# Conditioned transformer block: causal sigmoid attention, pooled mean branch, gated feed-forward

A Trainium2 kernel in Tile, and a series of changes to it. Each change is traced through the code, then its result is given.

Weights and tokens are split into a high and a low float32r part, and `mm3` forms each product with three TensorE matmuls into one PSUM bank. `pieces` computes the q, k and u chunks per 512-token block: q and k go to DRAM through `store_qk`, while `pool_ops` turns u into windowed means less u itself, which land in `mtd`. Attention walks `units` of head, query block and key block, takes keys, values and queries from slotted tiles through `kv` and `qts`, and weaves the remaining chunk work in through `fill`. The feed-forward then combines seven block products per matrix, and `down` finishes each row block with a norm, a gain and the residual. A tile keeps its slot or bank until every traced access to it is done, and generated semaphores order reads after writes across engines and DMA queues.

## The inputs

The reference program's inputs, by name, type and shape:

~~~text
x: float32 [1, 2048, 1024]
c: float32 [1, 1024]
w_cond: float32 [1, 1024, 6144]
b_cond: float32 [1, 6144]
g_mix_pre: float32 [1, 1024]
g_mix_post: float32 [1, 1024]
w_in: float32 [1, 1024, 2048]
w_pool: float32 [1, 4, 128, 128]
pool_scale: float32 [1, 512]
w_out: float32 [1, 1024, 1024]
g_ffn_pre: float32 [1, 1024]
g_ffn_post: float32 [1, 1024]
w_gate: float32 [1, 1024, 2816]
w_up: float32 [1, 1024, 2816]
w_down: float32 [1, 2816, 1024]
~~~

## The kernel

This version passes the check below. Parts that the changes do not touch are left out, as marked.

~~~python
import itertools
from contextlib import ExitStack
import concourse.bass as bass
import concourse.tile as tile
from concourse import mybir
from concourse.masks import make_identity
from concourse._compat import with_exitstack
F32 = mybir.dt.float32
F32R = mybir.dt.float32r
AF = mybir.ActivationFunctionType
ALU = mybir.AluOpType
ET = mybir.EngineType
PSUM = bass.MemoryType.PSUM
DRAM = bass.MemoryType.DRAM
P = 128
S = 2048
D = 1024
KC = D // P
HK = KC // 2
HEADS = 8
DH = 64
SBW = 512
NG = 4
DFF = 2816
NF = DFF // P
TB = 512
NTB = S // TB
NT = S // P
EPS = 1e-6
LAG = 2
OFF = 7
PRB = 6
FT = {"tr": 4, "gs": 3, "u4": 1, "gf": 1, "sr": 4, "s": 6, "u2": 2, "w320": 1, "u3": 2, "w321": 1, "p1": 1, "cu": 2}
PAIRS, HELD = 6, 4
HELD_AT = (20, 12)
RB = PAIRS - 1
LOAD_AT = (-20, -8)
SPLIT_AT = ((-14, -11, -8, -5), (-8, -6, -4, -2))
@with_exitstack
def block_kernel(ctx, tc, x, c, w_cond, b_cond, g_mix_pre, g_mix_post, w_in, w_pool,
# ... lines 41 to 46 left out
    w_pool = w_pool[0]
    def raw(ap):
        return ap.bitcast(F32)
    def split(hi, lo, src, low=nc.vector):
        nc.scalar.copy(hi, src)
        low.tensor_tensor(lo, src, raw(hi), ALU.subtract)
    def rows(w):
        return w.rearrange("(kc p) n -> p kc n", p=P)
    def mm3(ps, terms, first=True, last=True):
        n = len(terms)
        for i, ((lh, ll), (rh, rl)) in enumerate(terms):
            nc.tensor.matmul(ps, lh, rh, start=first and i == 0, stop=False)
            nc.tensor.matmul(ps, lh, rl, start=False, stop=False)
            nc.tensor.matmul(ps, ll, rh, start=False, stop=last and i == n - 1)
    def open_pool(stack, name, bufs=1, side=None):
        kw = {"side": side} if side else {}
        return stack.enter_context(tc.tile_pool(name=name, bufs=bufs, reuse_waits="tile", **kw))
    dram = ctx.enter_context(tc.tile_pool(name="dram", bufs=1, space=DRAM))
    const = ctx.enter_context(tc.tile_pool(name="const", bufs=1))
    def dt(name, shape):
        return dram.tile(shape, F32, tag=name, name=name)
# ... lines 68 to 73 left out
    h2d = [dt(f"h2d{i}", [P, KC, P]) for i in range(NT)]
    ga = [{n: dt(f"ga{sb}{n}", [P, NF // 2, TB]) for n in ("a11", "a12", "s1", "s2", "s3", "s4", "a22")} for sb in range(2)]
    f0d = [dt(f"f0d{i}", [P, TB]) for i in range(NT // 2)]
    lated = {n: [dt(f"late{n}{i}", [P, 4, P]) for i in range(4)] for n in ("t1", "t4")}
# ... lines 78 to 81 left out
    ident = const.tile([P, P], F32, tag="ident", name="ident")
    make_identity(nc, ident)
    mhalf = const.tile([P, 1], F32, tag="mhalf", name="mhalf")
    nc.vector.memset(mhalf, -0.5)
    sumsq = const.tile([P, 2 * KC], F32, tag="sumsq", name="sumsq")
    mods = {n: const.tile([P, KC], F32, tag=n, name=n) for n in ("af", "bf")}
    mods["am"], mods["bm"] = sumsq[:, 0:KC], sumsq[:, KC:]
    fx = None
    def ft(tag, name, shape=(P, TB)):
        return fx.tile(list(shape), F32, tag=tag, bufs=FT[tag], name=name)
    def rstd_of(pool, ss, name):
        v = pool.tile([P, 1], F32, tag="rs_v", bufs=2, name=f"{name}_v")
        nc.vector.tensor_scalar(v, ss, 1.0 / D, EPS, ALU.mult, ALU.add)
        r = pool.tile([P, 1], F32, tag="rs_r", bufs=4, name=f"{name}_r")
        nc.gpsimd.tensor_tensor(r, v, mhalf, ALU.pow)
        return r
    def modulated_t(pool, new_ps, xs, a, b, name):
        for half in range(2):
# ... lines 100 to 103 left out
            h32 = ft("tr", f"{name}_h{half}", (P, 4, P)) if pool is fx else pool.tile([P, 4, P], F32, tag="h32", bufs=4, name=f"{name}_h{half}")
# ... lines 105 to 116 left out
    psp = ctx.enter_context(tc.tile_pool(name="ps1", bufs=2, space=PSUM, reuse_waits="tile"))
# ... lines 118 to 120 left out
    def psum(tag, bufs, name):
        return psp.tile([P, TB], F32, tag=tag, bufs=bufs, name=name)
    turn = [0]
    def mm_ps(name, alone=False):
        turn[0] += 1
        return z_ps(name) if turn[0] % 2 and not alone else mm_only(name)
    def bank_cycle(*tags):
        tags = itertools.cycle(tags)
        return lambda name: psum(next(tags), 1, name)
    z_ps, t_ps, av_ps, mm_only = bank_cycle("z0", "z1", "z2"), bank_cycle("w0", "w1"), bank_cycle("a0", "a1"), bank_cycle("mm")
    ones = c1.tile([P, P], F32, tag="ones", name="ones")
    nc.vector.memset(ones, 1.0)
    ones_r = c1.tile([P, P], F32R, tag="ones_r", name="ones_r")
    nc.vector.tensor_copy(ones_r, ones)
    zero = c1.tile([P, 1], F32, tag="zero", name="zero")
    nc.vector.memset(zero, 0.0)
    rcnt = c1.tile([P, 16], F32, tag="rcnt", name="rcnt")
    for j in range(16):
        nc.gpsimd.memset(rcnt[:, j:j + 1], 1.0 / (j + 1))
    colv = c1.tile([P, 68], F32, tag="colv", name="colv")
    cs = c1.tile([P, KC], F32, tag="cs", name="cs")
    halo = [c1.tile([P, 16], F32, tag=f"halo{g}", name=f"halo{g}") for g in range(NG)]
    hts = ExitStack()
    wsp = open_pool(hts, "wsp", bufs=2, side="right")
    ha = open_pool(hts, "ha", side="right")
    hb = open_pool(hts, "hb", side="right")
    pro = ExitStack()
    hc = open_pool(pro, "hc", side="right")
    tokp = open_pool(pro, "tok", bufs=2, side="right")
    condst = ExitStack()
    cond = open_pool(condst, "cond", bufs=2, side="right")
    ht = {}
    lows = []
    c_sb = cond.tile([P, KC], F32, tag="c", bufs=1, name="c_sb")
    nc.sync.dma_start(c_sb, c[0].rearrange("(p kc) -> p kc", p=P))
    vrows = cond.tile([P, P], F32, tag="vrows", bufs=1, name="vrows")
# ... lines 157 to 160 left out
    nc.scalar.activation(cs, c_sb, AF.Sigmoid)
    nc.vector.tensor_tensor(cs, cs, c_sb, ALU.mult)
    tv = t_ps("tv")
    nc.tensor.transpose(tv[:, 0:68], vrows[0:68, :], ident[0:68, 0:68])
    nc.vector.tensor_copy(colv, tv[:, 0:68])
    wc_rows = w_cond.rearrange("(p kc) n -> p kc n", p=P)
    def cond_load(part, kc, wc):
        nc.sync.dma_start(wc, wc_rows[:, kc, part * D:(part + 1) * D])
        return wc
# ... lines 170 to 174 left out
    def new_wc(name):
        return cond.tile([P, D], F32, tag="wc", bufs=4, name=name)
    def new_acc(part):
        return cond.tile([P, D], F32, tag="acc", bufs=2, name=f"acc{part}")
    def column_part(acc, part, dst):
        ps = t_ps(f"cp{part}")
        for kc in range(KC):
            nc.tensor.matmul(ps[:, kc:kc + 1], acc[:, kc * P:(kc + 1) * P], ones[:, 0:1],
                             start=True, stop=True)
        nc.vector.tensor_tensor(dst, ps[:, 0:KC], colv[:, part * KC:(part + 1) * KC], ALU.add)
    def plus_one_times(dst, g0):
        nc.vector.scalar_tensor_tensor(dst, dst, 1.0, colv[:, g0:g0 + KC], ALU.add, ALU.mult)
    def gate_part(acc, part, g_post, dst):
        hi, lo = (tokp.tile([P, D], F32R, tag=tag, name=f"gs{part}{tag}") for tag in ("xt", "xs"))
# ... lines 189 to 202 left out
    def bias_load(part):
        gate_bias[part] = b = cond.tile([1, D], F32, tag="brow", bufs=1, name=f"br{part}")
        nc.sync.dma_start(b, b_cond[0:1, part * D:(part + 1) * D])
# ... lines 206 to 248 left out
    def normed_rows(tb, j, xs=None):
        t0 = tb * TB + j * P
        xt = tokp.tile([P, D], F32, tag="xt", name=f"xt{tb}_{j}")
        ss = tokp.tile([P, 1], F32, tag="ss", name=f"ss{tb}_{j}")
        if xs is None:
            xs = tokp.tile([P, D], F32, tag="xs", name=f"xs{tb}_{j}")
# ... lines 255 to 263 left out
        return xs
    def tokens(tb, k, cols=slice(0, TB)):
        if tb == 1:
            both = ht[1][k // HK]
            return both[:, 0, k % HK, cols], both[:, 1, k % HK, cols]
        return ht[tb][0][:, k, cols], ht[tb][1][:, k, cols]
    def new_tokens(tb):
        pool = {0: ha, 2: hb, 3: ha}[tb]
        ht[tb] = (pool.tile([P, KC, TB], F32R, tag="hi", name=f"hth{tb}"),
                  pool.tile([P, KC, TB], F32R, tag="lo", name=f"htl{tb}"))
    def put_tokens(tb, j, xs):
        hi, lo = ht[tb]
        cols = slice(j * P, (j + 1) * P)
        for kcs, h32 in modulated_t(tokp, t_ps, xs, mods["am"], mods["bm"], f"x{tb}_{j}"):
            eng = nc.gpsimd if kcs.start == 0 else nc.vector
            def low(h=hi[:, kcs, cols], l=lo[:, kcs, cols], src=h32, eng=eng):
                nc.scalar.copy(h, src)
                eng.tensor_tensor(l, src, raw(h), ALU.subtract)
# ... lines 282 to 285 left out
        if j == 3:
            lows.pop(0)()
    def token_ops(tb):
        new_tokens(tb)
        xs = normed_rows(tb, 0)
        yield
        for j in range(4):
            nxt = normed_rows(tb, j + 1) if j < 3 else None
            yield from put_tokens(tb, j, xs)
            xs = nxt
    def store_qk(tb, ps, dst, name):
        pool, tag, bufs = (tokp, "e", 2) if tb < 2 else (wst, "e", 1)
        both = pool.tile([P, 2, TB], F32R, tag=tag, bufs=bufs, name=f"{name}_{tb}")
        split(both[:, 0], both[:, 1], ps)
        nc.sync.dma_start(dst[tb].rearrange("l p t -> p l t"), raw(both))
        stored.add((name[0], int(name[1]), tb))
    def pool_ops(tb, ps, g):
        win = 2 << g
        u = up.tile([P, 16 + TB], F32, tag="u", name=f"u{g}_{tb}")
        m = None
        if tb > 1:
            m = up.tile([P, TB], F32, tag="um", name=f"um{g}_{tb}")
        def take():
            if m is None:
                nc.scalar.copy(u[:, 16:], ps)
            else:
                nc.scalar.mul(u[:, 16:], ps, 1.0 / win)
                nc.scalar.copy(m, ps)
            if tb == 2:
                nc.scalar.mul(u[:, 0:16], halo[g], 1.0 / win)
            else:
                nc.gpsimd.tensor_copy(u[:, 0:16], halo[g])
            nc.gpsimd.tensor_copy(halo[g], u[:, TB:TB + 16])
        yield take
        prev, step, ahead, n = u, 1, 1, 0
        while step < win:
            cur = up.tile([P, 16 + TB], F32, tag=f"us{n % 2}", name=f"us{g}_{tb}_{step}")
            yield lambda: (nc.gpsimd if attending else nc.vector).tensor_tensor(cur[:, ahead:], prev[:, ahead:],
                                                  prev[:, ahead - step:16 + TB - step], ALU.add)
            prev, step, ahead, n = cur, 2 * step, ahead + 2 * step, n + 1
        if m is None:
            m = up.tile([P, TB], F32, tag="um", name=f"um{g}_{tb}")
        def mean():
            if tb > 1:
                nc.gpsimd.tensor_tensor(m, prev[:, 16:], m, ALU.subtract)
                nc.sync.dma_start(mtd[tb][4 + g], m)
                return
            nc.vector.scalar_tensor_tensor(m, prev[:, 16:], 1.0 / win, u[:, 16:], ALU.mult, ALU.subtract)
            if tb == 0:
                first = up.tile([P, 16], F32, tag="uf", name=f"uf{g}")
                nc.vector.tensor_tensor(first[:, 0:win], prev[:, 16:16 + win], rcnt[:, 0:win], ALU.mult)
                nc.vector.tensor_tensor(m[:, 0:win], first[:, 0:win], u[:, 16:16 + win], ALU.subtract)
            nc.sync.dma_start(mtd[tb][4 + g], m)
        yield mean
    small, urgent = [], []
    stored = set()
    attending = False
    def run_small():
        if urgent:
            urgent.pop(0)()
        elif small:
            op = next(small[0], None)
            if op is None:
                small.pop(0)
                run_small()
            else:
                op()
    base = {"q": 0, "k": SBW, "u": 3 * SBW}
    def chunk_load(chunk, th, pair=None):
        kind, m = chunk
        nm = f"w{kind}{m}_{th}"
        w32 = wst.tile([P, KC, P], F32, tag="w32", name=f"{nm}_32")
        n0 = base[kind] + m * P
        nc.sync.dma_start(w32, rows(w_in)[:, :, n0:n0 + P])
        return (w32, *(pair or (wsp.tile([P, KC, P], F32R, tag="wh", name=f"{nm}_h"),
                                wsp.tile([P, KC, P], F32R, tag="wl", name=f"{nm}_l"))))
    def chunk_split(c, part):
        ks = slice(2 * part, 2 * part + 2)
        split(c[1][:, ks, :], c[2][:, ks, :], c[0][:, ks, :], nc.gpsimd)
    def pieces(th, chunks, tasks, loaded):
        loaded = dict(enumerate(loaded))
        todo = {}
        for n in {n: 0 for n, _ in tasks if n not in loaded}:
            at = KC * [n for n, _ in tasks].index(n)
            todo.setdefault(at + LOAD_AT[th], []).append((n, None))
            for part in range(4):
                todo.setdefault(at + SPLIT_AT[th][part], []).append((n, part))
        for at in sorted(at for at in todo if at < 0):
            for n, part in todo[at]:
                loaded[n] = chunk_load(chunks[n], th)
        for i, (n, tb) in enumerate(tasks):
            kind, m = chunks[n]
            ps = mm_ps(f"{kind}{m}_{tb}", attending)
            for k in range(KC):
                if k == 0 and th and todo.get(KC * i, [(0, 0)])[0][1] is None:
                    loaded[todo[KC * i][0][0]] = chunk_load(chunks[todo[KC * i][0][0]], th)
                    todo[KC * i].pop(0)
                w = loaded[n]
                mm3(ps, [((w[1][:, k, :], w[2][:, k, :]), tokens(tb, k))],
                    first=k == 0, last=k == KC - 1)
                for c, part in todo.get(KC * i + k, ()):
                    if part is None:
                        loaded[c] = chunk_load(chunks[c], th)
                    else:
                        chunk_split(loaded[c], part)
                if k == KC - 1:
                    take_chunk(chunks[n], tb, ps)
                if not attending:
                    run_small()
                elif urgent:
                    urgent.pop(0)()
                yield
            if th == 1:
                yield
    def take_chunk(chunk, tb, ps):
# ... lines 401 to 405 left out
        else:
            urgent.append(lambda: store_qk(tb, ps, (qd if kind == "q" else kd)[m], f"{kind}{m}"))
    def v_pieces(wvs, pool):
        for tb in (1, 0, 2, 3):
            for j in range(4):
                ps = mm_ps(f"v{tb}_{j}")
                cols = slice(j * P, (j + 1) * P)
                for k in range(KC):
                    mm3(ps, [(tokens(tb, k, cols), (wvs[0][:, k, :], wvs[1][:, k, :]))],
                        first=k == 0, last=k == KC - 1)
                    if k == KC - 1:
                        urgent.append(lambda a=(tb, j, ps, pool): store_v(*a))
                    run_small()
                    yield
    def store_v(tb, j, ps, pool):
        ve = tokp.tile([P, HEADS, 2, DH], F32R, tag="e", bufs=2, name=f"ve{tb}_{j}")
        split(ve[:, :, 0, :], ve[:, :, 1, :], ps.rearrange("p (h d) -> p h d", d=DH))
        nc.sync.dma_start(vd[tb][j * P:(j + 1) * P], raw(ve.rearrange("p h l d -> p h (l d)")))
    def drain_small():
        while small or urgent:
            run_small()
    def weave(main, sides):
        done = [0] * len(sides)
        for n, _ in enumerate(main):
            for i, (ops, first, every) in enumerate(sides):
                if n >= first + done[i] * every:
                    done[i] += 1
                    next(ops, None)
        for ops, _, _ in sides:
            for _ in ops:
                pass
    chunks = [("q", 0), ("k", 0), ("q", 1), ("u", 0), ("k", 1), ("u", 1), ("q", 2), ("u", 2), ("k", 2),
              ("u", 3), ("q", 3), ("k", 3)]
    early = [hb.tile([P, 4, D], F32, tag=tag, name=f"early_{tag}") for tag in ("hi", "lo")]
# ... lines 440 to 442 left out
    turned = hc.tile([P, KC, TB], F32, tag="hi", name="turned")
    wcs = hc.tile([P, 4, 2, TB], F32, tag="lo", name="wcs")
    loaded = []
    def row_load(tb, j):
        t0 = tb * TB + j * P
        nc.sync.dma_start(early[tb][:, j, :], xf[t0:t0 + P, :])
        return early[tb][:, j, :]
# ... lines 450 to 454 left out
    row = cond.tile([1, TB], F32, tag="brow", bufs=1, name="am_row")
    acc1 = cond.tile([P, D], F32, tag="acc", bufs=2, name="acc1")
# ... lines 457 to 471 left out
    def sums_load(half, pair):
        two = wcs[:, pair]
        wc = cond.tile([P, 2, TB], F32, tag="wc", bufs=4, name=f"wc1_{half}_{pair}")
# ... lines 475 to 506 left out
    def modulate(tb, kc, src):
        hi, lo = tokens(tb, kc)
        a, b = mods["am"][:, kc:kc + 1], mods["bm"][:, kc:kc + 1]
        h32 = tokp.tile([P, TB], F32, tag="h32", bufs=4, name=f"h{tb}_{kc}")
# ... lines 511 to 513 left out
    def modulate0(*ks):
        for kc in ks:
            modulate(0, kc, turned[:, kc, :])
# ... lines 517 to 545 left out
    loaded.append(chunk_load(chunks[2], 0, [tokp.tile([P, KC, P], F32R, tag="xs", name=f"third{n}") for n in "hl"]))
    coming += [sums_load(1, pair) for pair in range(2, 4)]
    ht[1] = [hb.tile([P, 2, HK, TB], F32R, tag="hi", name="ht1a")]
# ... lines 549 to 591 left out
    ht[1].append(hc.tile([P, 2, HK, TB], F32R, tag="lo", name="ht1b"))
    loaded.append(chunk_load(chunks[3], 0, [tokp.tile([P, KC, P], F32R, tag="xt", name=f"fourth{n}") for n in "hl"]))
# ... lines 594 to 599 left out
    spare = hc.tile([P, 4, D], F32, tag="hi", name="spare")
# ... lines 601 to 611 left out
    def v_weight_ops():
# ... lines 613 to 616 left out
        wvs.extend((pool, pool.tile([P, KC, SBW], F32R, tag="wvh", bufs=1, name="wvh"),
                    pool.tile([P, KC, SBW], F32R, tag="wvl", bufs=1, name="wvl")))
# ... lines 619 to 630 left out
    def pool_map_ops():
        pool = wvs[0]
        p32 = spare[:, 0].rearrange("p (k n) -> p k n", k=KC)
        nc.sync.dma_start(p32[:, 0:NG], w_pool.rearrange("g p n -> p g n"))
        yield
        for g in range(NG):
            wp.append([pool.tile([P, P], F32R, tag=f"wp{n}{g}", bufs=1, name=f"wp{n}{g}") for n in "hl"])
            pt = t_ps(f"wpt{g}")
            nc.tensor.transpose(pt[:, 0:P], p32[:, g], ident)
            nc.vector.tensor_scalar_mul(p32[:, g], pt[:, 0:P], colv[:, 64 + g:65 + g])
            yield
            split(*wp[g], p32[:, g])
            yield
    def out_weight_ops():
        w32 = hc.tile([P, KC, TB], F32, tag="hi", name="wo32")
        parts = hc.tile([P, 2, 4, TB], F32R, tag="lo", name="wo_parts")
        jobs = [(k, half) for k in (4, 5, 6, 7, 0, 1, 2, 3) for half in range(2)]
        def load(i):
            k, half = jobs[i]
            nc.sync.dma_start(w32[:, i % KC], w_out[k * P:(k + 1) * P, half * TB:(half + 1) * TB])
        def store(i):
            k, half = jobs[i]
            for l in range(2):
                nc.sync.dma_start(wod[k][l][:, half * TB:(half + 1) * TB], raw(parts[:, l, i % 4]))
        for i in range(4):
            load(i)
        for _ in range(6):
            yield
        pss = {}
        for i in range(len(jobs) + 1):
            if i < len(jobs):
                split(parts[:, 0, i % 4], parts[:, 1, i % 4], w32[:, i % KC], (nc.gpsimd, nc.vector)[i % 2])
                if jobs[i][0] < 4:
                    store(i)
            if i + 4 < len(jobs):
                load(i + 4)
            yield
            if i in pss:
                split(parts[:, 0, (i - 2) % 4], parts[:, 1, (i - 2) % 4], pss[i])
                store(i - 2)
                yield
            if i and jobs[i - 1][0] >= 4:
                pss[i + 1] = av_ps(f"wf{i}")
                mm3(pss[i + 1], [(wp[jobs[i - 1][0] - 4], (parts[:, 0, (i - 1) % 4], parts[:, 1, (i - 1) % 4]))])
                yield
    wp = []
    first_filler = chunk_load(("q", 0), 1)
    def first_filler_ops():
        for part in range(4):
            chunk_split(first_filler, part)
            yield
    weave(v_pieces(wvs[1:], wvs[0]), [(token_ops(2), 30, 3), (token_ops(3), 62, 3), (pool_map_ops(), 2, 2), (out_weight_ops(), 34, 2), (first_filler_ops(), 20, 4)])
    drain_small()
    pro.close()
    att = open_pool(ph1, "att", bufs=2)
    qkp = open_pool(ph1, "qk", bufs=2)
    kv = {}
    def block_loads(h, tb):
        hp, j = h // 2, h % 2
        r = slice(j * DH, (j + 1) * DH)
        kt = qkp.tile([P, TB], F32R, tag="kt", bufs=6, name=f"kt{h}_{tb}")
        vt = att.tile([P, 4, P], F32R, tag="vt", bufs=6, name=f"vt{h}_{tb}")
        kv[h, tb] = kt, vt
        qt = qkp.tile([P, 2, TB], F32R, tag="qt", name=f"qt{h}_{tb}")
        for l in range(2):
            half = slice(l * DH, (l + 1) * DH)
            nc.sync.dma_start(raw(qt[half]), qd[hp][tb][:, r, :].rearrange("l d t -> d l t"))
            nc.sync.dma_start(raw(kt[half]), kd[hp][tb][l, r, :])
        nc.sync.dma_start(raw(vt), vd[tb][:, h, :].rearrange("(b p) e -> p b e", p=P))
        return qt
    qts, carries, avs, wss = {}, {}, {}, {}
    scans = []
    def weights_step(u, i):
        h, tb, sc = u
        diag = sc == tb
        kt, qt = kv[h, sc][0], qts[h, tb]
        L = (i + 1) * P if diag else TB
        nm = f"{h}_{tb}_{sc}_{i}"
        z = z_ps(f"z{nm}")
        keys = kt[:, 0:L]
        nc.tensor.matmul(z[:, 0:L], qt[:, 0, i * P:(i + 1) * P], keys, start=True, stop=False)
        nc.tensor.matmul(z[:, 0:L], qt[:, 1, i * P:(i + 1) * P], keys, start=False, stop=True)
        sg = att.tile([P, TB], F32, tag="sg", bufs=5, name=f"sg{nm}")
        nc.scalar.activation(sg[:, 0:L], z[:, 0:L], AF.Sigmoid, scale=0.125)
        pr = att.tile([P, TB + 1], F32, tag="pr", bufs=PRB, name=f"pr{nm}")
        nc.scalar.activation(pr[:, 0:L], z[:, 0:L], AF.Sigmoid, scale=-0.125)
        scans.append((u, i, pr, sg, L, nm))
    def scan_step(u, i, pr, sg, L, nm):
# ... lines 719 to 727 left out
        if u[2]:
            carries[i] = att.tile([P, 1], F32, tag=f"carry{i}", bufs=2, name=f"carry{nm}")
            nc.gpsimd.tensor_copy(carries[i], pr[:, 0:1])
        w = att.tile([P, TB], F32, tag="w", bufs=OFF + 4, name=f"w{nm}")
        nc.gpsimd.tensor_tensor(w[:, 0:L], sg[:, 0:L], pr[:, 1:L + 1], ALU.mult)
        wss.setdefault(u, []).append(w)
    def turn_step(u, b):
# ... lines 735 to 741 left out
        wh = att.tile([P, TB], F32R, tag="wth", bufs=4, name=f"wth{nm}")
        wl = att.tile([P, TB], F32R, tag="wtl", bufs=4, name=f"wtl{nm}")
        split(wh[:, lo0:], wl[:, lo0:], wt[:, lo0:])
        return wh, wl, lo0
    def values_step(u, b, wh, wl, lo0):
# ... lines 747 to 752 left out
        av = avs[h, tb]
        vb = kv[h, sc][1][:, b, :]
        nc.tensor.matmul(av[:, lo0:], vb, wh[:, lo0:], start=first, stop=False)
        nc.tensor.matmul(av[:, lo0:], vb, wl[:, lo0:], start=False, stop=last)
        if last:
            end = (h, tb) == (HEADS - 1, NTB - 1)
            o1 = (up if end else wsp).tile([P, TB], F32, tag="um" if end else "o1", bufs=1, name=f"o1_{h}_{tb}")
            nc.scalar.copy(o1, av)
            for part, dst in enumerate((mtd, mld)):
                (nc.scalar if end else nc.sync).dma_start(dst[tb][hp, j * DH:(j + 1) * DH, :], o1[part * DH:(part + 1) * DH])
    def unit_loads(u):
        h, tb, sc = u
        if sc == tb:
            assert tb < 2 or {("q", h // 2, tb), ("k", h // 2, tb)} <= stored
            qts[h, tb] = block_loads(h, tb)
    chunks = []
    for hp in range(4):
        chunks += [("q", hp), ("k", hp)]
        chunks += [("u", g) for g in {1: (0,), 2: (1,), 3: (2, 3)}.get(hp, ())]
    def fillers():
        yield from pieces(1, chunks, tasks, [first_filler])
        while urgent:
            urgent.pop(0)()
    tasks = [(n, tb) for n in range(len(chunks) - 2) for tb in (2, 3)]
    tasks += [(n, tb) for tb in (2, 3) for n in (len(chunks) - 2, len(chunks) - 1)]
    fill = fillers()
    N_PIECES = 9 * 2 * len(chunks) + 1
    units = [(h, tb, sc) for h in range(HEADS) for tb in range(NTB) for sc in range(tb, -1, -1)]
    area = [2.5 if tb == sc else 4.0 for _, tb, sc in units]
    wo, wo_next = [], 0
    HB_FREE = N_PIECES - 18
    END = 79
    START = 34
    POOL_EVERY = 2
    for _ in range(START):
        next(fill)
    taken = START
    attending = True
    begin = psum("z2", 1, "begin")
    nc.vector.memset(begin, 0.0)
    nc.vector.tensor_copy(begin[:, TB - P:], ident)
    z_ps, t_ps, av_ps, mm_only = bank_cycle(*('z0', 'z1')), bank_cycle(*('w0', 'w1', 'a1')), bank_cycle(*('a0',)), bank_cycle(*('mm',))
    steps = [(u, i) for u in units for i in range(4)]
    def wo_load():
        nonlocal wo_next
# ... lines 798 to 800 left out
    SEQUENCE = [sb * NT // 2 + half * 4 + i for sb in range(2) for i in range(4) for half in range(2)]
    mixed = {}
    f_ps = bank_cycle("z0", "z1", "z2", "mm", "w0", "w1", "a0", "a1")
    def mix_load(T):
        tb, cols = T // 4, slice((T % 4) * P, (T % 4 + 1) * P)
        m32 = (wst if T in SEQUENCE[:2] else op0).tile([P, KC, P], F32, tag="w32", name=f"m32_{T}")
        nc.sync.dma_start(m32, mtd[tb][:, :, cols].rearrange("k p t -> p k t"))
        if T in SEQUENCE[:2]:
            if not l32s:
                both = wst.tile([P, 2, TB], F32R, tag="e", bufs=1, name="l32s")
                l32s.extend(raw(both[:, n]).rearrange("p (k t) -> p k t", k=HK) for n in range(2))
            l32 = l32s.pop(0)
        else:
            l32 = wsp.tile([P, HK, P], F32, tag="o1", bufs=1, name=f"l32_{T}")
        nc.sync.dma_start(l32, mld[tb][:, :, cols].rearrange("k p t -> p k t"))
        return T, m32, l32
    def mix_add(T, m32, l32):
        nc.gpsimd.tensor_tensor(m32[:, 0:HK], m32[:, 0:HK], l32, ALU.add)
        return T, m32
    def mix_split(T, m32):
        mh = wsp.tile([P, KC, P], F32R, tag="wh", name=f"mh_{T}")
        ml = wsp.tile([P, KC, P], F32R, tag="wl", name=f"ml_{T}")
# ... lines 823 to 836 left out
    FIRST_LOADS = (len(steps) - 14, len(steps) - 10)
    FIRST_SPLITS = (len(steps) - 3, len(steps) + 2)
    FIRST_ADDS = (len(steps) - 6, len(steps) - 1)
    PER_STEP = 3
# ... lines 841 to 849 left out
    for n in range(len(steps) + OFF):
        late_values = len(waiting) > LAG and waiting[0][0][1] == waiting[0][0][2] and waiting[0][1] == 0
        if len(waiting) > LAG and not late_values:
            values_step(*waiting.pop(0))
        if n < len(steps):
# ... lines 855 to 873 left out
        for pool, here in ((hb, not wo and taken >= HB_FREE), (ha, len(wo) == 4 and fill is None)):
            if here:
                hi, lo = (pool.tile([P, 4, D], F32R, tag=tag, name=f"wo_{pool.name}{tag}")
# ... lines 877 to 896 left out
    SBT = S // 2
    NTS = SBT // P
    HF = NF // 2
    used = [0]
    def operand(name):
        used[0] += 1
        pool = fx if fx is not None and used[0] % (RB + 1) == 0 else ring
        return [pool.tile([P, TB], F32R, tag=f"w{n}", bufs=1 if pool is fx else RB, name=f"{name}_{n}") for n in "hl"]
    def new_ops(pool, sb, names):
        return {n: (pool.tile([P, HK, TB], F32R, tag=f"{n}h", bufs=1, name=f"{n}h{sb}"),
                    pool.tile([P, HK, TB], F32R, tag=f"{n}l", bufs=1, name=f"{n}l{sb}")) for n in names}
    EARLY = ("b11", "b21", "t2", "t3")
    LATE = ("t1", "t4", "b22")
    def put(ops, n, cols, src, low=nc.vector):
        split(ops[n][0][:, :, cols], ops[n][1][:, :, cols], src, low)
    h2st, b22st = ExitStack(), ExitStack()
# ... lines 913 to 916 left out
    gm = op.tile([P, D], F32, tag="gm", bufs=1, name="gm")
    nc.sync.dma_start(gm, gmd)
    def after_mix(T):
        pss = mixed.pop(T)
        xt = op.tile([P, D], F32, tag="xt", name=f"xr{T}")
        nc.sync.dma_start(xt, xf[T * P:(T + 1) * P, :])
        ss = op.tile([P, 2], F32, tag="ss", name=f"mss{T}")
        x1 = op.tile([P, D], F32, tag="x1", name=f"x1_{T}")
# ... lines 925 to 936 left out
    def ffn_rows(T, xt, x1):
# ... lines 938 to 940 left out
        s2 = op.tile([P, 1], F32, tag="s2", name=f"s2_{T}")
# ... lines 942 to 946 left out
    held_rows = {}
    def put_h2(T, xs, pool=None):
        i, second = T % NTS % HK, T % NTS >= HK
        cols = slice(i * P, (i + 1) * P)
# ... lines 951 to 971 left out
    class Step:
        def __init__(self, pairs, split, mm, take=()):
            self.pairs, self.split, self.mm, self.take, self.ahead = pairs, split, mm, list(take), []
    def quarters(w32):
        return [w32[i][:, k:k + HK, :].rearrange("p k n -> p (k n)") for i in (0, 1) for k in (0, HK)]
    def matrix(kind, src, sb, j, take):
# ... lines 978 to 980 left out
        def load():
            if kind == "g":
                w32 = ring.tile([P, 2, KC, P], F32, tag="w32", bufs=1, name=f"{name}_32")
# ... lines 984 to 989 left out
        def s3():
            st["s3"] = ft("sr", f"{name}_s3")
            nc.gpsimd.tensor_tensor(st["s3"], st["a11"], st["s1"], ALU.subtract)
        def s1():
            nc.gpsimd.tensor_tensor(st["s1"], st["s1"], st["a22"], ALU.add)
        def s2():
            st["s2"] = ft("sr", f"{name}_s2")
            nc.gpsimd.tensor_tensor(st["s2"], st["s1"], st["a11"], ALU.subtract)
        def s4():
            st["s4"] = ft("sr", f"{name}_s4")
            nc.gpsimd.tensor_tensor(st["s4"], st["a12"], st["s2"], ALU.subtract)
        def plus(tag, ps, rest):
            t = ft("tr" if turn_back else tag, f"{tag}{name}")
            nc.vector.tensor_tensor(t, ps, rest, ALU.add)
            return t
        def take_p1(ps):
            st["p1"] = ft("tr" if turn_back else "cu" if sb == j == 0 and kind == "u" else "p1", f"p1{name}")
            nc.scalar.copy(st["p1"], ps)
        def take_p6(ps):
            st["u2"] = plus("u2", ps, st["p1"])
        def take_p7(ps):
            st["u3"] = plus("u3", ps, st["u2"])
        def take_p5(ps):
            take(1, 1, ps, st["u3"])
            st["u4"] = plus("u4", ps, st["u2"])
        def step(w, t, after):
            def split_w():
                h, l = operand(f"{name}_{w}")
                split(h, l, st[w])
                st[w + "r"] = [x.rearrange("p (k n) -> p k n", k=HK) for x in (h, l)]
            def mm():
                st["ps"] = ps = f_ps(f"{t}_{name}")
                (wh, wl), (th, tl) = st[w + "r"], ops[t]
                mm3(ps, [((wh[:, k, :], wl[:, k, :]), (th[:, k, :], tl[:, k, :])) for k in range(HK)])
                return ps
# ... lines 1025 to 1040 left out
        def take_gate(i, tb, ps, rest):
            s = ss[i, tb] = ft("s", f"s{sb}_{j}_{i}{tb}")
            nc.vector.tensor_tensor(s, ps, rest, ALU.add)
            nc.scalar.activation(s, s, AF.Silu)
        def keep(n, s):
            nc.sync.dma_start(ga[sb][n][:, j, :], s)
# ... lines 1047 to 1086 left out
        def one():
            n, t = next(st[4])
            nc.sync.dma_start(td[n][:, j, :], t)
# ... lines 1090 to 1135 left out
    def down(sb, dn):
# ... lines 1137 to 1140 left out
        def start():
            st["gf"] = gf = ft("gf", f"gf{sb}", (P, D))
            nc.sync.dma_start(gf, gfd)
            st["ss"] = sumsq.rearrange("p (r h) -> p r h", h=2)
            for n in ("v", "u"):
                st[n] = [ft(slots.pop(0), f"y{sb}_{n}{i}") for i in range(HK)]
        def add_block(ps, i, j, g, w):
            cols = slice(i * P, (i + 1) * P)
            mm3(ps, [((g[0][:, cols], g[1][:, cols]), w)], first=j == 0, last=j == HF - 1)
        def phase(n, a, b, parts, held=0):
            if b[0] == "b":
                src = wd_rows[b[1] == "2"][:, :, (b[2] == "2") * TB:][:, :, 0:TB]
            else:
                src = td[b]
            ph = {}
            QF = 3 if n == "p1" else 4
            def chunk(j):
                name = f"{sb}{n}_{j}"
                def load_g():
                    m = min(QF, HF - held - j)
                    quads.append(j)
                    if len(quads) % 2:
                        t = ring.tile([P, 4, TB], F32, tag="w32", bufs=1, name=f"g{name}")
                        t = [t[:, 0:2], t[:, 2:4]]
                    else:
                        t = [ft(f"w32{i}", f"g{name}{i}", (P, 2, TB)) for i in range(2)]
                    ph["gq", j // QF] = t
                    for i in range(0, m, 2):
                        nc.sync.dma_start(t[i // 2][:, 0:min(2, m - i)], ga[sb][a][:, j + i:j + min(m, i + 2), :])
                def load_w():
                    ph["w", j] = t = ft("tr", f"w{name}")
                    nc.sync.dma_start(t, src[:, j, :])
                def split_gw():
                    pairs = []
                    for kind, s in (("g", ph["gq", j // QF][j % QF // 2][:, j % QF % 2, :]), ("w", ph["w", j])):
                        pair = operand(f"{kind}{name}")
                        split(*pair, s)
                        pairs.append(pair)
                    ph[j] = pairs
                def mm():
                    if j == 0:
                        ph["ps"] = [f_ps(f"dn{sb}{n}_{i}") for i in range(HK)]
                    for i in range(HK):
                        add_block(ph["ps"][i], i, j, *ph[j])
                s = Step(2, split_gw, mm)
                if j % QF == 0:
                    s.ahead.append((5, load_g))
                s.ahead.append((5, load_w))
                if j == HF - 1:
                    s.take = [(1 + m + (i if n == "p3" and m < 2 else 2 * i), lambda i=i, f=f: f(i, ph["ps"][i]))
                              for i in range(HK) for m, f in enumerate(parts)]
                return s
            def held_load():
                for kind, rows_of in (("g", ga[sb][a]), ("w", src)):
                    ph[kind] = t = dn().tile([P, held, TB], F32, tag=f"{kind}k", bufs=1, name=f"{kind}k{sb}{n}")
                    nc.sync.dma_start(t, rows_of[:, HF - held:, :])
            def held_chunk(j):
                def split_gw():
                    ph[j] = [[dn().tile([P, TB], F32R, tag=f"{kind}k{l}", bufs=held, name=f"{kind}{sb}{n}_{j}{l}") for l in "hl"]
                             for kind in "gw"]
                    for kind, pair in zip("gw", ph[j]):
                        split(*pair, ph[kind][:, j - HF + held, :])
                s = Step(0, lambda: None, lambda: None)
                m = j - HF + held
                s.ahead.append((HELD_AT[1] + j - 2 * m, split_gw))
                if m == 0:
                    s.ahead.append((HELD_AT[0] + j, held_load))
                return s
            r = [held_chunk(j) if j >= HF - held else chunk(j) for j in range(HF)]
            if held:
                def tail(i):
                    def mm():
                        for j in range(HF - held, HF):
                            add_block(ph["ps"][i], i, j, *ph[j])
                    total, weigh, bank, other = parts
                    after = [(i - 1, other)] * (i > 0) + [(i, total)] + [(i - 1, bank)] * (i > 0) + [(i, weigh)]
                    if i == HK - 1:
                        after += [(i, bank), (i, other)]
                    return Step(0, lambda: None, mm, [(1, lambda i=i, f=f: f(i, ph["ps"][i])) for i, f in after])
                r += [tail(i) for i in range(HK)]
            return r
        def add(t, ps, rest):
            nc.vector.tensor_tensor(t, ps, rest, ALU.add)
        def square(t, row, half, junk):
            nc.scalar.activation(junk, t, AF.Square, scale=D ** -0.5, accum_out=st["ss"][:, row, half:half + 1])
        def half_done(t, row, half, junk, eng=nc.gpsimd):
            square(t, row, half, junk)
            eng.tensor_tensor(t, t, st["gf"][:, half * TB:(half + 1) * TB], ALU.mult)
        def row_tile(tag, kind, row):
            if not sb:
                return ft(tag, f"{kind}{sb}_{row}{tag}")
            return dn().tile([P, TB], F32, tag=f"{kind}{tag}", bufs=NTS, name=f"{kind}{sb}_{row}{tag}")
# ... lines 1233 to 1239 left out
        def norm(row):
            r = st["ss"][:, row, 0:1]
            nc.vector.scalar_tensor_tensor(r, r, EPS, st["ss"][:, row, 1:2], ALU.add, ALU.add)
            nc.gpsimd.tensor_tensor(r, r, mhalf, ALU.pow)
        def store(row, half, src):
            T = sb * NTS + row
            nc.sync.dma_start(of[T * P:(T + 1) * P, half * TB:(half + 1) * TB], src)
        def last_finish(row, half, t, src=None):
            r, x1 = st["ss"][:, row, 0:1], st["x1", row][half]
            if src is not None:
                nc.vector.scalar_tensor_tensor(t, src, r, x1, ALU.mult, ALU.add)
            else:
                nc.scalar.mul(t, t, r)
                nc.gpsimd.tensor_tensor(t, t, x1, ALU.add)
            store(row, half, t)
        def finish(row, c):
            r = st["ss"][:, row, 0:1]
            T = sb * NTS + row
# ... lines 1258 to 1265 left out
        def first_half(row, ps, rest):
            c = st["c", row] = row_tile("gs", "c", row)
            add(c, ps, rest)
# ... lines 1269 to 1277 left out
        def p1(i, ps):
            nc.scalar.copy(st["u"][i], ps)
            if sb:
                fetch(HK + i)
        def p2(i, ps):
            first_half(i, ps, st["u"][i])
            if sb:
                fetch(i)
        def p6(i, ps):
            add(st["u"][i], ps, st["u"][i])
        def p7(i, ps):
            add(st["v"][i], ps, st["u"][i])
        def p5(i, ps):
            first_half(HK + i, ps, st["v"][i])
# ... lines 1292 to 1296 left out
        def p4(i, ps):
            add(st["v"][i], ps, st["v"][i])
        def p4_end(i, ps):
            finish(HK + i, (st["v"][i], st["c", HK + i]))
            if not sb:
                fetch((HK + i + 2) % NTS)
        def p3_done(i, ps):
            half_done(st["u"][i], i, 1, ps)
        def p3_end(i, ps):
            finish(i, (st["c", i], st["u"][i]))
            if not sb and i + 2 < HK:
                fetch(i + 2)
        def last_parts(kind, half, row):
            def total(i, ps):
                nc.vector.tensor_tensor(ps, ps, st[kind][i], ALU.add)
                square(ps, row(i), half, st[kind][i])
            def weigh(i, ps):
                r, s0 = (st["ss"][:, row(i), h:h + 1] for h in (0, 1 - half))
                nc.scalar.activation(r, st["ss"][:, row(i), half:half + 1], AF.Identity, bias=s0)
                nc.gpsimd.tensor_tensor(r, r, mhalf, ALU.pow)
                nc.vector.tensor_tensor(ps, ps, st["gf"][:, half * TB:(half + 1) * TB], ALU.mult)
            def bank(i, ps):
                last_finish(row(i), half, st[kind][i], ps)
            def other(i, ps):
                c = st["c", row(i)]
                last_finish(row(i), 1 - half, c, c if row(i) == HK - 1 else None)
            return [total, weigh, bank, other]
        p4_parts = [p4, lambda i, ps: half_done(st["v"][i], HK + i, 0, ps), lambda i, ps: norm(HK + i), p4_end]
        p3_parts = [p6, p3_done, lambda i, ps: norm(i), p3_end]
        if sb:
            p4_parts = last_parts("v", 0, lambda i: HK + i)
            p3_parts = last_parts("u", 1, lambda i: i)
        r = []
        for n, a, b, parts in (
                ("p1", "a11", "b11", [p1]),
                ("p2", "a12", "b21", [p2, lambda i, ps: first_half_done(i, ps)]),
                ("p6", "s2", "t2", [p6]),
                ("p7", "s3", "t3", [p7]),
                ("p5", "s1", "t1", [p6, p5, p5_done]),
                ("p4", "a22", "t4", p4_parts),
                ("p3", "s4", "b22", p3_parts)):
# ... lines 1338 to 1342 left out
    def halves():
        def switch():
# ... lines 1345 to 1348 left out
            ops = new_ops(open_pool(h2st, "ops1"), 1, EARLY + LATE)
        def last():
            h2st.close()
            pools[1] = open_pool(dnst, "dn1")
# ... lines 1353 to 1374 left out
    def produce(T):
# ... lines 1376 to 1384 left out
        if T == SEQUENCE[-1]:
            hts.close()
            fx = open_pool(ctx, "fx", side="right")
            for tag, bufs in FT.items():
                if tag == "w320":
                    for l in "hl":
                        fx.tile([P, TB], F32R, tag=f"w{l}", bufs=1, name=f"first_w{l}")
                fx.tile([P, D if tag in ("gf", "w320", "w321") else TB], F32, tag=tag, bufs=bufs, name=f"first_{tag}")
# ... lines 1393 to 1435 left out
_INS = ["x", "c", "w_cond", "b_cond", "g_mix_pre", "g_mix_post", "w_in", "w_pool", "pool_scale",
        "w_out", "g_ffn_pre", "g_ffn_post", "w_gate", "w_up", "w_down"]
_OUT = ((1, S, D), "float32")
def kernel(**inputs):
# ... lines 1440 to 1444 left out
    for name in _INS:
        a = _np.ascontiguousarray(inputs[name])
        arrays[f"in_{name}_dram"] = a
        args.append(nc.dram_tensor(f"in_{name}_dram", a.shape, mybir.dt.from_np(a.dtype), kind="ExternalInput").ap())
    o = nc.dram_tensor("out_0_dram", _OUT[0], F32, kind="ExternalOutput").ap()
# ... lines 1450 to 1454 left out
~~~

## The check

Each version is built for the chip and then run in the instruction-level simulator with its race detector on. The run must end, and the outputs must be finite and agree with the reference within bounds. A version can fail by a data race (a PSUM bank conflict among them), a semaphore race, a deadlock, NaN or inf, wrong values, a read of memory that it has not written, or a refusal by the build. The simulator fills memory that was never written with NaN and refuses most reads of bytes that still belong to an earlier tile. Tile gives a tile its slot at its first write; tiles of one tag take their slots in the order in which the code first writes them, while other ready work may be reordered; a deadlock over slots is found when the kernel is built.

## Change 1, to the kernel above

~~~diff
--- before.py
+++ after.py
@@ -335,12 +335,19 @@
                 first = up.tile([P, 16], F32, tag="uf", name=f"uf{g}")
                 nc.vector.tensor_tensor(first[:, 0:win], prev[:, 16:16 + win], rcnt[:, 0:win], ALU.mult)
                 nc.vector.tensor_tensor(m[:, 0:win], first[:, 0:win], u[:, 16:16 + win], ALU.subtract)
-            nc.sync.dma_start(mtd[tb][4 + g], m)
+            waiting_stores.append([10, lambda: nc.sync.dma_start(mtd[tb][4 + g], m)])
         yield mean
-    small, urgent = [], []
+    small, urgent, waiting_stores = [], [], []
+    def run_stores(pieces):
+        for entry in list(waiting_stores):
+            entry[0] -= pieces
+            if entry[0] <= 0:
+                waiting_stores.remove(entry)
+                entry[1]()
     stored = set()
     attending = False
     def run_small():
+        run_stores(1)
         if urgent:
             urgent.pop(0)()
         elif small:
~~~

The change replaces the immediate store of m to mtd for tb 0 and 1 with an entry in waiting_stores, counted down by run_small. Two things are to be checked: whether every entry is issued before mix_load reads mtd, and whether each delayed store reads m before a later um tile is written into its slot.

For `tb > 1`, `mean` stores directly and returns, so `waiting_stores` receives 8 entries: four groups for each of blocks 0 and 1. `drain_small` loops until `small` and `urgent` are empty, so all 8 exist when the `START` loop begins. That loop takes 34 pieces with `attending` still `False`. A task yields 8 times after a `run_small` and once more without one; 34 is 3 × 9 + 7, which gives 31 calls. Each call begins with `run_stores(1)` even when both queues are empty, and an entry is due after 10. Every store is traced before `attending = True`, and `mix_load` is defined only below that. Its read of `mtd` is ordered after the write by generated semaphores.

Each lambda holds the `m`, `tb` and `g` of its own `pool_ops` call, and `mean` is the last op to write `m`. The tile keeps its slot until the delayed DMA is done, so a later `um` tile's first write waits for it. The DMA needs only the earlier writers of `m`, so that wait closes no circle.

Verdict: it passes the check.

Result: the version passed the check.

## Change 2, to the kernel above

~~~diff
--- before.py
+++ after.py
@@ -84,6 +84,7 @@
     mhalf = const.tile([P, 1], F32, tag="mhalf", name="mhalf")
     nc.vector.memset(mhalf, -0.5)
     sumsq = const.tile([P, 2 * KC], F32, tag="sumsq", name="sumsq")
+    u_sum = const.tile([P, 1], F32, tag="u_sum", name="u_sum")
     mods = {n: const.tile([P, KC], F32, tag=n, name=n) for n in ("af", "bf")}
     mods["am"], mods["bm"] = sumsq[:, 0:KC], sumsq[:, KC:]
     fx = None
@@ -1144,9 +1145,9 @@
             st["ss"] = sumsq.rearrange("p (r h) -> p r h", h=2)
             for n in ("v", "u"):
                 st[n] = [ft(slots.pop(0), f"y{sb}_{n}{i}") for i in range(HK)]
-        def add_block(ps, i, j, g, w):
+        def add_block(ps, i, j, g, w, stop=HF - 1):
             cols = slice(i * P, (i + 1) * P)
-            mm3(ps, [((g[0][:, cols], g[1][:, cols]), w)], first=j == 0, last=j == HF - 1)
+            mm3(ps, [((g[0][:, cols], g[1][:, cols]), w)], first=j == 0, last=j == stop)
         def phase(n, a, b, parts, held=0):
             if b[0] == "b":
                 src = wd_rows[b[1] == "2"][:, :, (b[2] == "2") * TB:][:, :, 0:TB]
@@ -1181,7 +1182,7 @@
                     if j == 0:
                         ph["ps"] = [f_ps(f"dn{sb}{n}_{i}") for i in range(HK)]
                     for i in range(HK):
-                        add_block(ph["ps"][i], i, j, *ph[j])
+                        add_block(ph["ps"][i], i, j, *ph[j], HF - 1 - (held if i == HK - 1 else 0))
                 s = Step(2, split_gw, mm)
                 if j % QF == 0:
                     s.ahead.append((5, load_g))
@@ -1209,14 +1210,29 @@
             r = [held_chunk(j) if j >= HF - held else chunk(j) for j in range(HF)]
             if held:
                 def tail(i):
+                    if i == HK - 1:
+                        return last_tail(i)
                     def mm():
                         for j in range(HF - held, HF):
                             add_block(ph["ps"][i], i, j, *ph[j])
                     total, weigh, bank, other = parts
                     after = [(i - 1, other)] * (i > 0) + [(i, total)] + [(i - 1, bank)] * (i > 0) + [(i, weigh)]
-                    if i == HK - 1:
-                        after += [(i, bank), (i, other)]
                     return Step(0, lambda: None, mm, [(1, lambda i=i, f=f: f(i, ph["ps"][i])) for i, f in after])
+                def last_tail(i):
+                    total, weigh, bank, other = parts
+                    def mm():
+                        ph["ps", i] = [f_ps(f"dn{sb}{n}_{i}{half}") for half in "ab"]
+                        for half, ps in enumerate(ph["ps", i]):
+                            cols = slice(half * TB // 2, (half + 1) * TB // 2)
+                            for j in range(HF - held, HF):
+                                (gh, gl), (wh, wl) = ph[j]
+                                mm3(ps[:, 0:TB // 2], [((gh[:, i * P:(i + 1) * P], gl[:, i * P:(i + 1) * P]), (wh[:, cols], wl[:, cols]))],
+                                    first=j == HF - held, last=j == HF - 1)
+                    def after():
+                        other(i - 1, ph["ps"][i - 1])
+                        bank(i - 1, ph["ps"][i - 1])
+                        end_of_last(i, ph["ps", i])
+                    return Step(0, lambda: None, mm, [(1, after)])
                 r += [tail(i) for i in range(HK)]
             return r
         def add(t, ps, rest):
@@ -1318,9 +1334,35 @@
             def bank(i, ps):
                 last_finish(row(i), half, st[kind][i], ps)
             def other(i, ps):
-                c = st["c", row(i)]
-                last_finish(row(i), 1 - half, c, c if row(i) == HK - 1 else None)
+                last_finish(row(i), 1 - half, st["c", row(i)])
             return [total, weigh, bank, other]
+        def begin_of_last(i, ps):
+            u = st["u"][i]
+            nc.vector.tensor_tensor(u, ps, u, ALU.add)
+        def end_of_last(i, pss):
+            row, u, c = i, st["u"][i], st["c", i]
+            x1c, x1u = st["x1", row]
+            s0, s1 = (st["ss"][:, row, h:h + 1] for h in range(2))
+            part = u_sum
+            for n in range(2):
+                cols = slice(n * TB // 2, (n + 1) * TB // 2)
+                ps = pss[n][:, 0:TB // 2]
+                nc.vector.tensor_tensor(ps, ps, u[:, cols], ALU.add)
+                nc.scalar.activation(u[:, cols], ps, AF.Square, scale=D ** -0.5, accum_out=(part, s1)[n])
+                nc.vector.tensor_tensor(ps, ps, st["gf"][:, TB + n * TB // 2:TB + (n + 1) * TB // 2], ALU.mult)
+                if n == 0:
+                    nc.scalar.activation(s0, s0, AF.Identity, bias=part)
+            nc.vector.tensor_tensor(s1, s1, s0, ALU.add)
+            nc.gpsimd.tensor_tensor(s1, s1, mhalf, ALU.pow)
+            cut = 5 * DH
+            for n in range(2):
+                cols = slice(n * TB // 2, (n + 1) * TB // 2)
+                nc.vector.scalar_tensor_tensor(u[:, cols], pss[n][:, 0:TB // 2], s1, x1u[:, cols], ALU.mult, ALU.add)
+            store(row, 1, u)
+            nc.scalar.mul(c[:, 0:cut], c[:, 0:cut], s1)
+            nc.gpsimd.tensor_tensor(c[:, 0:cut], c[:, 0:cut], x1c[:, 0:cut], ALU.add)
+            nc.vector.scalar_tensor_tensor(c[:, cut:], c[:, cut:], s1, x1c[:, cut:], ALU.mult, ALU.add)
+            store(row, 0, c)
         p4_parts = [p4, lambda i, ps: half_done(st["v"][i], HK + i, 0, ps), lambda i, ps: norm(HK + i), p4_end]
         p3_parts = [p6, p3_done, lambda i, ps: norm(i), p3_end]
         if sb:
~~~

The change computes the last row block's held chunks as two half-width sums in separate PSUM tiles and finishes that row in end_of_last. Two things are to be checked: whether the unheld chunks' sum in ph["ps"][HK - 1] is added into st["u"][HK - 1] before end_of_last reads it, and whether the banks that f_ps gives last_tail hold no tile still to be read.

`HF` is 11 and `HELD` is 4, so in the held phase `mm` sums chunks 0 to 6 into the four tiles of `ph["ps"]`. For i = 0 to 2, `tail` adds chunks 7 to 10 to the same tile and `total` reads it. For i = 3, `last_tail` opens a pair under `ph["ps", i]`, starts it at `j == HF - held`, and `end_of_last` adds that pair to `st["u"][i]`. The tails read `ph["ps"]` only at 0, 1 and 2, and `s.take` needs chunk 10, which is held. `begin_of_last`, which would add the tile of i = 3 into `u`, is a new name that the diff holds only in its `def`. The first place fails: seven of eleven chunks are dropped.

`f_ps` cycles eight one-slot banks, so each half waits until its bank's earlier tile has been read. By the Trainium skill's page on PSUM, a starting matmul clears bits in its own bank only. That place holds.

Rows 1408 to 1535 get a wrong second half, and their scale `s1` is wrong too, so the values are finite but far off.

Verdict: it gives wrong values.

Result: the version gave wrong values.

~~~text
output 0 (1, 2048, 1024): relative error 8.091e-02 (under 2e-2 is asked for); farthest at (0, 1452, 694): 3.3794708251953125 for -2.352921724319458
~~~

## Change 3, on top of change 1

~~~diff
--- before.py
+++ after.py
@@ -335,9 +335,14 @@
                 first = up.tile([P, 16], F32, tag="uf", name=f"uf{g}")
                 nc.vector.tensor_tensor(first[:, 0:win], prev[:, 16:16 + win], rcnt[:, 0:win], ALU.mult)
                 nc.vector.tensor_tensor(m[:, 0:win], first[:, 0:win], u[:, 16:16 + win], ALU.subtract)
-            waiting_stores.append([10, lambda: nc.sync.dma_start(mtd[tb][4 + g], m)])
+            later(10, lambda: nc.sync.dma_start(mtd[tb][4 + g], m))
         yield mean
     small, urgent, waiting_stores = [], [], []
+    def later(pieces, store):
+        if attending:
+            store()
+        else:
+            waiting_stores.append([pieces, store])
     def run_stores(pieces):
         for entry in list(waiting_stores):
             entry[0] -= pieces
@@ -347,7 +352,6 @@
     stored = set()
     attending = False
     def run_small():
-        run_stores(1)
         if urgent:
             urgent.pop(0)()
         elif small:
~~~

The change issues pooled stores at once when attending is true, queues them in waiting_stores otherwise, and removes the run_stores call from run_small. Two things are to be checked: whether every store queued while attending is false is issued before mix_load reads its part of mtd, and whether each queued store's m is read before its um slot takes another tile.

`mean` runs for blocks 0 and 1 inside `small`, which `drain_small` empties before `pro.close()`. `attending` turns `True` only after the `START` loop, so `later` appends all 8 of these stores to `waiting_stores`. Only `run_stores` takes an entry out and calls it. The version it starts from calls `run_stores` in one place, the first line of `run_small`, and this diff deletes that line. The definition stays, the counts stay at 10, and no DMA is traced for any entry.

Blocks `mtd[0][4]` to `mtd[0][7]` and the same four of `mtd[1]` are thus never written. `mix_load(0)` reads `mtd[tb][:, :, cols]`, 8 × 128 × 128 elements, of which the four attention blocks are written and the four pooled blocks are not. The simulator's NaN fill stands in half of that read; a chip would mix in whatever bytes lay there.

The `um` slots are not harmed. A lambda that is never called traces no access, so each `m` is released after its writers, and blocks 2 and 3 store theirs directly. The missing stores alone make the result nonfinite.

Verdict: it produces NaN or inf.

Result: the version produced NaN or inf.

~~~text
NonfiniteError: mtd0_96 has 65536 nan elements, 50%
~~~

## Change 4, to the kernel above

~~~diff
--- before.py
+++ after.py
@@ -688,15 +688,16 @@
     def block_loads(h, tb):
         hp, j = h // 2, h % 2
         r = slice(j * DH, (j + 1) * DH)
-        kt = qkp.tile([P, TB], F32R, tag="kt", bufs=6, name=f"kt{h}_{tb}")
-        vt = att.tile([P, 4, P], F32R, tag="vt", bufs=6, name=f"vt{h}_{tb}")
-        kv[h, tb] = kt, vt
         qt = qkp.tile([P, 2, TB], F32R, tag="qt", name=f"qt{h}_{tb}")
         for l in range(2):
-            half = slice(l * DH, (l + 1) * DH)
-            nc.sync.dma_start(raw(qt[half]), qd[hp][tb][:, r, :].rearrange("l d t -> d l t"))
-            nc.sync.dma_start(raw(kt[half]), kd[hp][tb][l, r, :])
-        nc.sync.dma_start(raw(vt), vd[tb][:, h, :].rearrange("(b p) e -> p b e", p=P))
+            nc.sync.dma_start(raw(qt[l * DH:(l + 1) * DH]), qd[hp][tb][:, r, :].rearrange("l d t -> d l t"))
+        for sc in {0: (0,), 1: (1,), 2: (2, 1, 0), 3: (3,)}[tb]:
+            kt = qkp.tile([P, TB], F32R, tag="kt", bufs=6, name=f"kt{h}_{tb}_{sc}")
+            vt = att.tile([P, 4, P], F32R, tag="vt", bufs=6, name=f"vt{h}_{tb}_{sc}")
+            kv[h, sc] = kt, vt
+            for l in range(2):
+                nc.sync.dma_start(raw(kt[l * DH:(l + 1) * DH]), kd[hp][sc][l, r, :])
+            nc.sync.dma_start(raw(vt), vd[sc][:, h, :].rearrange("(b p) e -> p b e", p=P))
         return qt
     qts, carries, avs, wss = {}, {}, {}, {}
     scans = []
@@ -768,7 +769,7 @@
     chunks = []
     for hp in range(4):
         chunks += [("q", hp), ("k", hp)]
-        chunks += [("u", g) for g in {1: (0,), 2: (1,), 3: (2, 3)}.get(hp, ())]
+        chunks += [("u", g) for g in {1: (0,), 3: (1, 2, 3)}.get(hp, ())]
     def fillers():
         yield from pieces(1, chunks, tasks, [first_filler])
         while urgent:
~~~

The change makes block_loads fetch key and value blocks 2, 1 and 0 together at tb 2, and moves chunk u1 behind k3. Two things are to be checked: whether six kt and six vt slots cover all tiles still to be read through kv, and whether pool_ops for the consecutive u chunks reads each ps and up tile before its bank or slot is rewritten.

Per head, `block_loads` now first-writes 1, 1, 3 and 1 `kt` tiles at tb 0 to 3, and as many `vt` tiles; each tag has 6 slots. The tiles of tb 0 and 1 serve no unit past tb 1, because `kv[h, 1]` and `kv[h, 0]` are rebound at tb 2. A step of tb 1 traced after the rebinding reads the same bytes of `kd` and `vd`. Units of tb 3 read 4 tiles, which leaves two slots for the next head's first two loads. Its next three loads wait on reads by earlier units, which need only tiles loaded before them. Six slots suffice without a circle.

A u chunk's `ps` is read only in `take`, by two ScalarE instructions; the later ops use `u`, `m` and the `us` tiles. The bank and the slots stay taken until those reads are done, and the later ops of one u chunk are all traced before the `take` of the next, so a waiting `take` blocks none of its predecessors. Each group meets `halo[g]` in the order tb 2, tb 3. q3 and k3 come earlier, so the `stored` assertion is met sooner, and u2 and u3 still close `tasks`.

Verdict: it passes the check.

Result: the version passed the check.

## Change 5, on top of change 1

~~~diff
--- before.py
+++ after.py
@@ -86,6 +86,11 @@
     sumsq = const.tile([P, 2 * KC], F32, tag="sumsq", name="sumsq")
     mods = {n: const.tile([P, KC], F32, tag=n, name=n) for n in ("af", "bf")}
     mods["am"], mods["bm"] = sumsq[:, 0:KC], sumsq[:, KC:]
+    def lay_out(pool, tags, pad):
+        for tag, bufs, words in tags:
+            pool.tile([P, words], F32, tag=tag, bufs=bufs, name=f"first_{tag}")
+        pool.tile([P, pad], F32, tag="pad", bufs=1, name="pad")
+    lay_out(const, (), 48)
     fx = None
     def ft(tag, name, shape=(P, TB)):
         return fx.tile(list(shape), F32, tag=tag, bufs=FT[tag], name=name)
@@ -335,9 +340,14 @@
                 first = up.tile([P, 16], F32, tag="uf", name=f"uf{g}")
                 nc.vector.tensor_tensor(first[:, 0:win], prev[:, 16:16 + win], rcnt[:, 0:win], ALU.mult)
                 nc.vector.tensor_tensor(m[:, 0:win], first[:, 0:win], u[:, 16:16 + win], ALU.subtract)
-            waiting_stores.append([10, lambda: nc.sync.dma_start(mtd[tb][4 + g], m)])
+            later(10, lambda: nc.sync.dma_start(mtd[tb][4 + g], m))
         yield mean
     small, urgent, waiting_stores = [], [], []
+    def later(pieces, store):
+        if attending:
+            store()
+        else:
+            waiting_stores.append([pieces, store])
     def run_stores(pieces):
         for entry in list(waiting_stores):
             entry[0] -= pieces
@@ -347,7 +357,6 @@
     stored = set()
     attending = False
     def run_small():
-        run_stores(1)
         if urgent:
             urgent.pop(0)()
         elif small:
@@ -784,7 +793,7 @@
     tasks += [(n, tb) for tb in (2, 3) for n in (len(chunks) - 2, len(chunks) - 1)]
     fill = fillers()
     N_PIECES = 9 * 2 * len(chunks) + 1
-    units = [(h, tb, sc) for h in range(HEADS) for tb in range(NTB) for sc in range(tb, -1, -1)]
+    units = [(h, tb, sc) for half in range(2) for h in range(HEADS) for tb in (2 * half, 2 * half + 1) for sc in range(tb, -1, -1)]
     area = [2.5 if tb == sc else 4.0 for _, tb, sc in units]
     wo, wo_next = [], 0
     HB_FREE = N_PIECES - 18
~~~

The change pads const, issues pooled stores at once while attending and queues them otherwise, drops run_small's run_stores call, and orders units by halves of tb. Two things are to be checked: whether the kt and vt tiles in kv from the first half still hold their slots when the second half reads them, and whether every waiting_stores entry is issued before mtd is read.

`units` now runs tb 0 and 1 for all 8 heads before any tb 2. `unit_loads` calls `block_loads` at each `sc == tb`, so the first half first-writes 16 `kt` and 16 `vt` tiles. Each is needed again: unit (0, 2, 0) reads `kv[0, 0]`, and `kv` still names the tile of the first half. Both tags have 6 slots, which heads 0, 1 and 2 fill.

`kt3_0` therefore waits for one of these six, and `kt0_0`, like the other five, is free only after scores of the second half: in its case those of (0, 2, 0) and (0, 3, 0). Those need `qt0_2` and `qt0_3`. Tag `qt` has 2 slots and is first written in code order, so these queries come after `qt4_0`. That tile waits for `qt3_0` or `qt3_1`, and units (3, 0, 0) and (3, 1, 0), which read them, both take their keys from `kt3_0`. The circle is closed, with `vt3_0` stuck in the same way.

At the second place, the diff removes the only call of `run_stores`, so the 8 stores queued for blocks 0 and 1 are never traced and `mtd` keeps unwritten parts. That fault would show only in a run; the slot deadlock is met first, when the kernel is built.

Verdict: it deadlocks.

Result: the version deadlocked.

~~~text
DeadlockException: Deadlock detected!
Tile wo_hahi_10975 (needed by I-10977, InstDMACopy from kernel.py::815) is waiting for a slot of tag 'hi' of pool 'ha' (bufs=1); all of that tag's slots are held by hth3_2138.
Tile wo_halo_10976 (needed by I-10978, InstDMACopy from kernel.py::815) is waiting for a slot of tag 'lo' of pool 'ha' (bufs=1); all of that tag's slots are held by htl3_2139.
Tile kt3_0_3603 (needed by I-3607, InstDMACopy from kernel.py::714) is waiting for a slot of tag 'kt' of pool 'qk' (bufs=6); all of that tag's slots are held by kt0_0_2756, kt0_1_2811, kt1_0_2977, kt1_1_3075, kt2_0_3289, kt2_1_3389.
[cut]
~~~
